# A change to a kernel

A Trainium2 kernel in raw Bass. Each change is traced through the code before it is run; then its result is given, and at the end why.

## The inputs

From the reference program:

~~~python
D_MODEL = 1024
BATCH = 1
SEQ = 256
DEPTH = 2
CHUNK = 64
EPS = 1e-6
N_BRANCHES = 2
D_CONV = D_MODEL
CONV_KERNEL = 31
D_POOL = D_MODEL
POOL_WINDOWS = (2, 4, 8, 16)
N_POOL_GROUPS = len(POOL_WINDOWS)
POOL_GROUP = D_POOL // N_POOL_GROUPS
D_IN = 2 * D_CONV + D_POOL + N_BRANCHES * D_MODEL
N_MOD = 6
PEER_HEADS = 8
PEER_NKEYS = 128
PEER_EXPERTS = PEER_NKEYS * PEER_NKEYS
PEER_DKEY = 256
PEER_DHALF = PEER_DKEY // 2
PEER_TOPK = 16
PEER_BLOCK = 128
kernel_name = "hybrid_gated_conv_pool_peer_encoder"
_drawn_inputs = setup_inputs
def setup_inputs(seed: int = 0) -> dict:
    key = jax.random.key(seed)
    ks = jax.random.split(key, 24)
    f32 = jnp.float32
    L, D = DEPTH, D_MODEL
    nrm = lambda k, shape, s: jax.random.normal(k, shape, f32) * s
    return {
        "x": nrm(ks[0], (BATCH, SEQ, D), 1.0),
        "c": nrm(ks[1], (BATCH, D), 1.0),
        "ada_w": nrm(ks[2], (L, D, N_MOD * D), 0.5 * D ** -0.5),
        "ada_b": nrm(ks[3], (L, N_MOD * D), 0.02),
        "norm1_g": 1.0 + nrm(ks[4], (L, D), 0.05),
        "w_in": nrm(ks[5], (L, D, D_IN), D ** -0.5),
        "b_in": nrm(ks[6], (L, D_IN), 0.02),
        "conv_w": nrm(ks[7], (L, CONV_KERNEL, D_CONV), CONV_KERNEL ** -0.5),
        "conv_b": nrm(ks[8], (L, D_CONV), 0.02),
        "conv_ln_g": 1.0 + nrm(ks[9], (L, D_CONV), 0.05),
        "conv_ln_b": nrm(ks[10], (L, D_CONV), 0.02),
        "w_conv_out": nrm(ks[11], (L, D_CONV, D), D_CONV ** -0.5),
        "pool_w": nrm(ks[12], (L, N_POOL_GROUPS, POOL_GROUP, POOL_GROUP), POOL_GROUP ** -0.5),
        "pool_scale": 0.5 + nrm(ks[13], (L, D_POOL), 0.1),
        "w_out": nrm(ks[14], (L, D, D), D ** -0.5),
        "b_out": nrm(ks[15], (L, D), 0.02),
        "norm2_g": 1.0 + nrm(ks[16], (L, D), 0.05),
        "peer_wq": nrm(ks[17], (L, D, PEER_HEADS * PEER_DKEY), D ** -0.5),
        "peer_keys": nrm(ks[18], (L, PEER_HEADS, 2, PEER_NKEYS, PEER_DHALF), PEER_DHALF ** -0.5),
        "peer_u": nrm(ks[19], (L, PEER_EXPERTS, D), D ** -0.5),
        "peer_v": nrm(ks[20], (L, PEER_EXPERTS, D), 1.0),
        "final_g": 1.0 + nrm(ks[21], (D,), 0.05),
    }
def setup_inputs(seed=0):
    import zlib
    import numpy as np
    out = dict(_drawn_inputs(seed))
    spreads = {}
    factors = {'b_in': 3.423, 'conv_b': 2.781, 'conv_ln_b': 3.377}
    for name, (base, spread) in spreads.items():
        noise = np.random.default_rng([zlib.crc32(name.encode()), seed]).standard_normal(out[name].shape)
        drawn = base * np.exp(spread * noise) if base else spread * noise
        out[name] = __import__('jax').numpy.asarray(drawn.astype(out[name].dtype))
    for name, factor in factors.items():
        out[name] = (out[name] * factor).astype(out[name].dtype)
    return out
~~~

## The kernel

This version passes the check below. Parts that the changes do not touch are left out, as marked.

~~~python
import numpy as np
import concourse.bass as bass
from concourse import mybir
from concourse.alu_op_type import AluOpType as ALU
from contextlib import ExitStack
F32 = mybir.dt.float32
F32R = mybir.dt.float32r
U32 = mybir.dt.uint32
ACT = mybir.ActivationFunctionType
AX = mybir.AxisListType
P = 128
D = 1024
T = 256
DEPTH = 2
KD = D // P
# ... lines 16 to 23 left out
TOPK = 16
CHUNKS = NKEYS
EPS = 1e-6
NEG = -3.0e38
SLOTS = 4
SLOT = 2048
SEC = 1024
NB = SEC // SLOTS
# ... lines 32 to 40 stand in the diff
S_V = S_U + USECS
N_SEC = S_V + USECS
V_N1, V_BIN, V_CB, V_LG, V_LB, V_PS, V_BO, V_N2 = 0, 8, 48, 56, 64, 72, 80, 88
ROWS_A = 96
V_ADAB, V_C, V_FG = ROWS_A, ROWS_A + 48, ROWS_A + 56
ROWS_B = 64
NVEC = ROWS_A + ROWS_B
M_SH1, M_SC1, M_G1, M_SH2, M_SC2, M_G2 = (KD * i for i in range(6))
TG = 4
NTG = T // TG
def build(nc, x, c, ada_w, ada_b, norm1_g, w_in, b_in, conv_w, conv_b, conv_ln_g, conv_ln_b, w_conv_out,
          pool_w, pool_scale, w_out, b_out, norm2_g, peer_wq, peer_keys, peer_u, peer_v, final_g, out):
    ctx = ExitStack()
    with ctx:
        def sb(name, shape, dt=F32, stack=ctx):
            return stack.enter_context(nc.sbuf_tensor(name, shape, dt))
        def sem(name):
            return ctx.enter_context(nc.semaphore(name))
        ring = sb("ring", [P, SLOTS, SLOT])
        x_t = sb("x_t", [P, KD, T])
        ident = sb("ident", [P, P])
        mean_w = sb("mean_w", [P, P])
        iota = sb("iota", [P, P])
# ... lines 64 to 75 stand in the diff
        sq = sb("sq", [P, KD, T], stack=mix)
        scaled = sb("scaled", [P, KD, T], stack=mix)
        u_pad = sb("u_pad", [P, KD, PADC + T], stack=mix)
        conv = sb("conv", [P, KD, T], stack=mix)
        p_pad = sb("p_pad", [P, KD, PADP + T], stack=mix)
        win_a = sb("win_a", [P, KD, PADP + T], stack=mix)
        win_b = sb("win_b", [P, KD, PADP + T], stack=mix)
        gates_q = sb("gates_q", [P, HP, T], stack=mix)
        gate_a, gate_b, q_t = gates_q[:, 0:KD, :], gates_q[:, KD:2 * KD, :], gates_q
        pool_out = sb("pool_out", [P, KD, T], stack=mix)
        val_y = sb("val_y", [P, KD, T], stack=mix)
# ... lines 87 to 97 left out
        st_lo = sb("st_lo", [P, 2, D], F32R)
        idx_t = sb("idx_t", [P, 3, T])
        part = ExitStack()
        h_hi = sb("h_hi", [P, KD, T], F32R, stack=part)
        h_lo = sb("h_lo", [P, KD, T], F32R, stack=part)
# ... lines 103 to 108 stand in the diff
        def tail(at, n, dt=F32):
            v = gs[:, R0 + at:R0 + at + n]
            return v if dt is F32 else v.bitcast(dt)
        scores = tail(0, TT * HP * P)
        B0 = TT * HP * P
        top_v = tail(B0, 512)
        top_i = tail(B0 + 512, 512)
        logits = tail(B0 + 1024, 256)
        picks = tail(B0 + 1280, 768)
        cand = tail(B0 + 2048, 256)
        cand2 = tail(B0 + 2304, 256)
        pick_hot = tail(B0 + 2560, 256)
        pick_hot2 = tail(B0 + 2816, 256)
        work = tail(B0 + 3072, P)
        work2 = tail(B0 + 3200, P)
        best_v = tail(B0 + 3328, TOPK)
        best_i = tail(B0 + 3344, TOPK, U32)
        pos = tail(B0 + 3360, TOPK, U32)
        pos_f = tail(B0 + 3376, TOPK)
# ... lines 128 to 132 left out
        ring_full = [sem(f"ring_full{s}") for s in range(SLOTS)]
        slot_read = [sem(f"slot_read{s}") for s in range(SLOTS)]
# ... lines 135 to 137 left out
        out_done = sem("out_done")
        consts_ready = sem("consts_ready")
        start_mm = sem("start_mm")
        vecs_ready = sem("vecs_ready")
        c_ready = sem("c_ready")
# ... lines 143 to 148 stand in the diff
        root_ready = sem("root_ready")
        scaled_ready = sem("scaled_ready")
        h_ready = sem("h_ready")
        h_lo_ready = sem("h_lo_ready")
        z_out = sem("z_out")
# ... lines 154 to 158 left out
        pool_mm = sem("pool_mm")
# ... lines 160 to 162 left out
        q_out = sem("q_out")
# ... lines 164 to 170 left out
        s_act = sem("s_act")
        logits_ready = sem("logits_ready")
        expo_ready = sem("expo_ready")
        picks_ready = sem("picks_ready")
# ... lines 175 to 180 stand in the diff
        v_hi_ready = sem("v_hi_ready")
        v_lo_ready = sem("v_lo_ready")
        pv_mm = sem("pv_mm")
        o_a = sem("o_a")
# ... lines 185 to 189 left out
        ada_v, in_v, co_v, wo_v, wq_v = (kview(w) for w in (ada_w, w_in, w_conv_out, w_out, peer_wq))
# ... lines 191 to 194 left out
        def slot_done(eng, s, l, section, i=0):
            eng.wait_ge(slot_read[s], (l * N_SEC + i) + (section + 2))
        passed = sem("passed")
        def wait_alone(eng, semaphore, value):
            eng.wait_ge(semaphore, value)
            eng.sem_inc(passed, 1)
        block = ctx.enter_context(nc.Block())
        @block.sync
# ... lines 203 to 214 stand in the diff
            def experts(l, w):
# ... lines 216 to 223 stand in the diff
                stream(l, S_U, USECS, experts(l, u_v))
                stream(l, S_V, USECS, experts(l, v_v))
            sp.wait_ge(fin_ready, 2)
            sp.dma_start(out[0].rearrange("(a p) d -> p a d", p=P), o_sb).then_inc(out_done, 16)
            sp.wait_ge(out_done, 16)
        @block.gpsimd
        def _(pool):
# ... lines 231 to 235 left out
            pool.iota(iota[:, :], pattern=[[1, P]], base=0, channel_multiplier=0,
                      allow_small_or_imprecise_dtypes=True)
            pool.drain()
            pool.affine_select(out=ident[:, :], in_=ident[:, :], compare_op=ALU.not_equal, fill=1.0,
                               base=0, pattern=[[-1, P]], channel_multiplier=1).then_inc(consts_ready, 1)
            with pool.Fori(0, DEPTH) as l:
                wait_alone(pool, x_ready, l * 2 + 1)
                pool.memset(p_pad[:, :, 0:PADP], 0.0)
                wait_alone(pool, z_out, l * (N_IN * KD) + (KD + 3 * KD))
                pool.drain()
                def window(dst, src, g, lo, shift):
                    k = 2 * g
                    end = PADP + T
                    pool.tensor_tensor(dst[:, k:KD, lo:end], src[:, k:KD, lo:end],
                                       src[:, k:KD, lo - shift:end - shift], ALU.add)
                    pool.drain()
# ... lines 252 to 255 left out
                for g, w in enumerate(WINDOWS):
                    v = (win_a, win_b)[g % 2][:, 2 * g:2 * g + 2, PADP:PADP + T]
                    pool.tensor_scalar(v[:, :, w - 1:T], v[:, :, w - 1:T], 1.0 / w, None, ALU.mult)
                    pool.tensor_tensor(v[:, :, 0:w - 1], v[:, :, 0:w - 1],
                                       inv_n[:, 0:w - 1].unsqueeze(1).broadcast_to([P, 2, w - 1]), ALU.mult)
                pool.drain()
                for g, w in enumerate(WINDOWS):
                    v = (win_a, win_b)[g % 2][:, 2 * g:2 * g + 2, PADP:PADP + T]
                    last = pool.tensor_tensor(v, v,
                                              p_pad[:, 2 * g:2 * g + 2, PADP:PADP + T], ALU.subtract)
                last.then_inc(pooled_ready, 1)
# ... lines 267 to 281 stand in the diff
                at = 0
                for w, n in ((norm1_g, 8), (b_in, 40), (conv_b, 8), (conv_ln_g, 8), (conv_ln_b, 8),
                             (pool_scale, 8), (b_out, 8), (norm2_g, 8)):
                    act.dma_start(rows[at:at + n, 2 * l, :], w[l].rearrange("(r p) -> r p", p=P)).then_inc(rows_in, 16)
                    at += n
                act.dma_start(rows[0:48, 2 * l + 1, :], ada_b[l].rearrange("(r p) -> r p", p=P)).then_inc(rows_in, 16)
# ... lines 288 to 294 stand in the diff
            act.activation(c_act[:, :], vecs[:, V_C:V_C + KD], ACT.Silu).then_inc(c_ready, 1)
            def norm_root(l, n, per):
# ... lines 297 to 302 stand in the diff
                    act.dma_start(cw_n[:, i, :], cw_v[l, 124 * i:124 * i + 124, :]).then_inc(small_in, 16)
                for i in range(2):
                    act.dma_start(keys_n[:, KD * i:KD * (i + 1), :],
# ... lines 306 to 324 stand in the diff
                act.activation(root[:, :], ps[:, 6, 0:T], ACT.Sqrt, bias=eps[:, 0:1]).then_inc(root_ready, 1)
                for k in range(KD):
# ... lines 327 to 332 stand in the diff
                    act.activation(scaled[:, j, :], ps[:, j, 0:T], ACT.Identity, bias=g1b[:, j:j + 1],
                                   scale=mod[:, M_G1 + j:M_G1 + j + 1]).then_inc(res_ready, 1)
                act.wait_ge(x_ready, l * 2 + 2)
                norm_root(l, 3, 3)
                for k in range(KD):
                    act.wait_ge(scaled_ready, l * (3 * KD) + (2 * KD + k + 1))
                    act.activation(h[:, k, :], scaled[:, k, :], ACT.Identity, bias=mod[:, M_SH2 + k:M_SH2 + k + 1])
                    act.activation(h_hi[:, k, :], scaled[:, k, :], ACT.Identity,
                                   bias=mod[:, M_SH2 + k:M_SH2 + k + 1]).then_inc(h_ready, 1)
                for j in range(HP):
                    if j % 2 == 0:
                        slot_done(act, j % KD // 2, l, S_Q + j // KD)
                    act.activation(q_t[:, j, :], ps[:, j % KD, 0:T], ACT.Copy).then_inc(q_out, 1)
                act.wait_ge(score_mm, l * TT + 2)
                act.activation(scores[:, HP * P:2 * HP * P].rearrange("p (b n) -> p b n", n=512),
                               ps[:, 4:8, :], ACT.Copy).then_inc(score_a, 1)
                def round_u(sec, n):
                    sec, n = sec + n // CSEC, n % CSEC
                    cc, b = sec * CSEC + n, n % 2
                    if b == 0:
                        act.wait_ge(ut_mm, (l * (CHUNKS // 2) + sec * (CSEC // 2)) + (n // 2 + 1))
                    else:
                        slot_done(act, n // CPS, l, S_U, sec)
                    act.wait_ge(s_mm, (l * CHUNKS + cc) + 1)
                    act.activation(st_hi[:, b, :].rearrange("p (a n) -> p a n", a=2),
                                   ps[:, 2 * b:2 * b + 2, :], ACT.Copy).then_inc(ut_hi, 1)
                def gelu(cc, b):
                    act.wait_ge(s_mm, (l * CHUNKS + cc) + 3)
                    act.activation(gs[:, bass.ds(cc * T, T)], ps[:, 4 + b, 0:T], ACT.Gelu).then_inc(s_act, 1)
# ... lines 362 to 367 left out
                with act.Fori(0, 10) as i:
                    u_section(i)
                act.wait_ge(logits_ready, l + 1)
                act.activation(expo, shifted, ACT.Exp).then_inc(expo_ready, 1)
# ... lines 372 to 377 stand in the diff
                        b = n % 2
                        if n % CPS == 0:
                            act.wait_ge(ring_full[n // CPS], (l * N_SEC + i) * 16 + (S_V + 1) * 16)
                        act.wait_ge(pv_mm, (l * CHUNKS + i * CSEC) + (n + 1))
                        act.activation(st_hi[:, b, :], ring[:, n // CPS, b * D:(b + 1) * D], ACT.Copy)
                        act.activation(p_hi[:, b, :], gs[:, bass.ds(i * (CSEC * T) + n * T, T)],
                                       ACT.Copy).then_inc(v_hi_ready, 1)
                act.wait_ge(pv_mm, l * CHUNKS + (CHUNKS + 2))
                act.activation(o_sb[:, 0, :].rearrange("p (a n) -> p a n", a=2), ps[:, 0:2, :], ACT.Copy).then_inc(o_a, 1)
# ... lines 387 to 389 left out
            act.activation(o_sb[:, 0, :].rearrange("p (a n) -> p a n", a=2), ps[:, 0:2, :], ACT.Copy).then_inc(fin_ready, 1)
        @block.vector
        def _(dve):
            dve.sem_inc(ut_lo, 2)
            dve.sem_inc(w_used, 2)
# ... lines 395 to 401 left out
            def norm_scale(l, n, gain):
                dve.wait_ge(root_ready, n)
                dve.reciprocal(rs[:, :], root[:, :])
                dve.drain()
                for k in range(KD):
                    dve.scalar_tensor_tensor(scaled[:, k, :], x_t[:, k, :], gain(k), rs[:, :], ALU.mult,
                                             ALU.mult).then_inc(scaled_ready, 1)
            with dve.Fori(0, DEPTH) as l:
                dve.wait_ge(x_ready, l * 2 + 1)
                dve.tensor_copy(lv[:, :], vecs[:, bass.ds(l * NVEC, NVEC)])
                dve.memset(u_pad[:, :, 0:PADC], 0.0)
                dve.wait_ge(setup_mm, l + 1)
# ... lines 414 to 425 stand in the diff
                    dve.wait_ge(z_out, l * (N_IN * KD) + (KD + KD + j + 1))
                    dve.tensor_tensor(u_pad[:, j, PADC:PADC + T], val_y[:, j, :], sq[:, j, :], ALU.mult)
                dve.drain()
                for k in range(KD):
                    dve.tensor_scalar(conv[:, k, :], u_pad[:, k, 0:T], cw[:, k:k + 1],
                                      lv[:, V_CB + k:V_CB + k + 1], ALU.mult, ALU.add)
                with dve.Fori(1, TAPS) as tap:
                    dve.drain()
                    for k in range(KD):
# ... lines 435 to 440 stand in the diff
                for j in range(KD):
                    dve.wait_ge(pool_mm, l * KD + (j + 1))
                    dve.scalar_tensor_tensor(pool_out[:, j, :], ps[:, j // 2, (j % 2) * T:(j % 2 + 1) * T],
                                             lv[:, V_PS + j:V_PS + j + 1], gate_b[:, j, :], ALU.mult,
                                             ALU.mult).then_inc(pool_ready, 1)
                dve.wait_ge(root_ready, l * 3 + 2)
                dve.reciprocal(rs[:, :], root[:, :])
                dve.drain()
                for k in range(KD):
                    dve.tensor_tensor(scaled[:, k, :], conv[:, k, :], rs[:, :], ALU.mult).then_inc(scaled_ready, 1)
                for j in range(KD):
                    if j % 2 == 0:
                        slot_done(dve, j // 2, l, S_CO)
                    dve.tensor_tensor(val_y[:, j, :], ps[:, j, 0:T], gate_a[:, j, :], ALU.mult)
                dve.drain()
                dve.tensor_tensor(val_y[:, :, :], val_y[:, :, :], pool_out[:, :, :], ALU.add).then_inc(y_ready, 1)
                for j in range(KD):
                    dve.wait_ge(res_ready, l * KD + (j + 1))
                    last = dve.tensor_tensor(x_t[:, j, :], x_t[:, j, :], scaled[:, j, :], ALU.add)
                last.then_inc(x_ready, 1)
                norm_scale(l, l * 3 + 3, lambda k: amp[:, 1, k:k + 1])
                for k in range(KD):
                    dve.wait_ge(h_ready, l * (2 * KD) + (KD + k + 1))
                    last = dve.tensor_tensor(h_lo[:, k, :], h[:, k, :], h_hi[:, k, :].bitcast(F32), ALU.subtract)
# ... lines 465 to 468 left out
                def rest_u(cc, b):
                    dve.wait_ge(ut_hi, (l * CHUNKS + cc) + 3)
                    dve.tensor_tensor(st_lo[:, b, :].rearrange("p (a n) -> p a n", a=2), ps[:, 2 * b:2 * b + 2, :],
                                      st_hi[:, b, :].bitcast(F32).rearrange("p (a n) -> p a n", a=2),
                                      ALU.subtract).then_inc(ut_lo, 1)
                def top16(values, spare, n_idx):
                    dve.max(best_v[:, 0:8], values)
                    dve.drain()
                    dve.match_replace(out=spare, in_to_replace=best_v[:, 0:8], in_values=values, imm_value=NEG)
                    dve.max_index(n_idx[:, 0:8], best_v[:, 0:8], values)
                    dve.drain()
                    dve.max(best_v[:, 8:16], spare)
                    dve.drain()
                    dve.max_index(n_idx[:, 8:16], best_v[:, 8:16], spare)
                    dve.drain()
                with dve.Fori(0, 4) as i:
                    for n in range(CSEC):
                        rest_u(i * CSEC + n, n % 2)
                        dve.tensor_copy(work, scores[:, bass.ds(i * (CSEC * P) + n * P, P)])
                        dve.drain()
                        top16(work, work2, best_i)
# ... lines 490 to 501 stand in the diff
                                top_v[:, bass.ds(at + TOPK, TOPK)].unsqueeze(1).broadcast_to([P, TOPK, TOPK]), ALU.add)
                            dve.drain()
# ... lines 504 to 533 stand in the diff
                dve.reciprocal(total_r, total)
                dve.drain()
# ... lines 536 to 545 stand in the diff
                with dve.Fori(12, USECS) as i:
                    for n in range(CSEC):
                        rest_u(i * CSEC + n, n % 2)
                def hot_rows(g, b):
                    for k in range(TG):
                        t = g * TG + k
                        last = dve.tensor_scalar(hot1[:, b, k, :], iota[:, :], idx_t[:, 0, bass.ds(t, 1)],
                                                 idx_t[:, 2, bass.ds(t, 1)], ALU.is_equal, ALU.mult)
                    last.then_inc(hot1_ready, 1)
                def weigh(g, b):
                    dve.wait_ge(w_mm, (l * NTG + g) + 3)
                    acts = gs[:, :].rearrange("p (c t) -> p t c", t=T)[:, bass.ds(g * TG, TG), :]
                    dve.tensor_tensor(acts, acts, ps[:, b, :].rearrange("p (t c) -> p t c", t=TG),
                                      ALU.mult).then_inc(w_used, 1)
# ... lines 560 to 562 left out
                with dve.Fori(0, NTG // 2 - 1) as i:
# ... lines 564 to 566 left out
                for b in range(2):
                    weigh(NTG - 2 + b, b)
                dve.drain()
                with dve.Fori(0, USECS) as i:
                    for n in range(CSEC):
                        b = n % 2
                        dve.wait_ge(v_hi_ready, (l * CHUNKS + i * CSEC) + (n + 1))
                        v = dve.tensor_tensor(st_lo[:, b, :], ring[:, n // CPS, b * D:(b + 1) * D],
                                              st_hi[:, b, :].bitcast(F32), ALU.subtract)
                        if b == CPS - 1:
                            v.then_inc(slot_read[n // CPS], 1)
                        dve.tensor_tensor(p_lo[:, b, :], gs[:, bass.ds(i * (CSEC * T) + n * T, T)],
                                          p_hi[:, b, :].bitcast(F32), ALU.subtract).then_inc(v_lo_ready, 1)
# ... lines 580 to 582 left out
                for k in range(KD):
                    last = dve.scalar_tensor_tensor(x_t[:, k, :], ps[:, 4 + k // 2, (k % 2) * T:(k % 2 + 1) * T],
                                                    mod[:, M_G2 + k:M_G2 + k + 1], x_t[:, k, :], ALU.mult, ALU.add)
# ... lines 586 to 590 left out
        def _(pe):
            for s in range(SLOTS):
                pe.sem_inc(slot_read[s], 1)
            pe.sem_inc(s_mm, 2)
            pe.sem_inc(w_mm, 2)
            pe.sem_inc(pv_mm, 2)
# ... lines 597 to 603 left out
            xin = val_y[:, :, :].rearrange("p (a k) t -> p a (k t)", a=TT)
            def to_channels(src):
                for k in range(KD):
                    for a in range(TT):
                        last = pe.transpose(ps[:, 4 + k // 2, (k % 2) * T + a * P:(k % 2) * T + (a + 1) * P],
                                            src[:, a, k * P:(k + 1) * P], ident[:, :])
# ... lines 610 to 612 left out
            def mean_of(src, bank):
                for k in range(KD):
                    last = pe.matmul(ps[:, bank, 0:T], mean_w[:, :], src[:, k, :], start=(k == 0), stop=(k == KD - 1))
                return last
            def section(l, first, i, src, before=None):
                for j in range(KD):
                    s, half = j // 2, j % 2
                    if half == 0:
                        pe.wait_ge(ring_full[s], (l * N_SEC + i) * 16 + (first + 1) * 16)
                    if before:
                        before(j)
                    for k in range(KD):
                        last = pe.matmul(ps[:, j, 0:T], ring[:, s, k * NB + half * P:k * NB + (half + 1) * P],
# ... lines 626 to 631 stand in the diff
                for j in range(HP):
                    pe.transpose(ps[:, j // 4, (j % 4) * P:(j % 4 + 1) * P], keys_n[:, j, :], ident[:, :])
                for i in range(2):
                    last = pe.transpose(ps[:, 4, i * 124:(i + 1) * 124], cw_n[:, i, :], ident[0:124, 0:124])
# ... lines 636 to 657 stand in the diff
                    g, half = j // 2, j % 2
                    for k in range(2):
                        last = pe.matmul(ps[:, j // 2, half * T:(half + 1) * T],
                                         pw[:, 2 * g + k, half * P:(half + 1) * P],
                                         (win_a, win_b)[g % 2][:, 2 * g + k, PADP:PADP + T],
                                         start=(k == 0), stop=(k == 1))
                    last.then_inc(pool_mm, 1)
                pe.wait_ge(conv_ready, l + 1)
                mean_of(conv, 7).then_inc(cen_mm, 1)
                pe.wait_ge(sq_ready, l * 3 + 2)
                mean_of(sq, 6).then_inc(mean_mm, 1)
                pe.wait_ge(pool_ready, l * KD + KD)
                pe.wait_ge(conv_act, l * KD + KD)
                section(l, S_CO, 0, conv)
                pe.wait_ge(y_ready, l + 1)
                section(l, S_OUT, 0, val_y)
# ... lines 674 to 676 left out
                with pe.Fori(0, N_Q) as i:
                    section(l, S_Q, i, h, lambda j: pe.wait_ge(q_out, (l * HP + i * KD) + (j + 1)))
                pe.wait_ge(q_out, l * HP + (HP + KD))
                for a in range(TT):
                    for j in range(HP):
                        last = pe.matmul(ps[:, 4 * a + j // 4, (j % 4) * P:(j % 4 + 1) * P],
                                         q_t[:, j, a * P:(a + 1) * P], keys_t[:, j, :], start=True, stop=True)
# ... lines 684 to 687 left out
                def turn_u(sec, n):
                    sec, n = sec + n // CSEC, n % CSEC
                    cc, b, s = sec * CSEC + n, n % 2, n // CPS
                    if n % CPS == 0:
                        pe.wait_ge(ring_full[s], (l * N_SEC + sec) * 16 + (S_U + 1) * 16)
                    pe.wait_ge(ut_hi, (l * CHUNKS + cc) + 1)
                    pe.wait_ge(ut_lo, (l * CHUNKS + cc) + 1)
                    for k in range(KD):
                        last = pe.transpose(ps[:, 2 * b + k // 4, (k % 4) * P:(k % 4 + 1) * P],
                                            ring[:, s, b * D + k * P:b * D + (k + 1) * P], ident[:, :])
                    last.then_inc(slot_read[s] if b == CPS - 1 else ut_mm, 1)
# ... lines 699 to 716 left out
                with pe.Fori(0, 12) as i:
                    u_section(i)
                pe.wait_ge(picks_ready, l + 1)
                for a in range(3):
                    for t in range(TT):
                        last = pe.transpose(ps[:, 6 + a // 2, (a % 2) * T + t * P:(a % 2) * T + (t + 1) * P],
                                            picks[:, a * T + t * P:a * T + (t + 1) * P], ident[:, :])
                last.then_inc(picks_mm, 1)
                with pe.Fori(12, USECS - 1) as i:
                    u_section(i)
                u_section(USECS - 1, last=True)
                with pe.Fori(0, NTG // 2) as i:
# ... lines 729 to 735 stand in the diff
                        last.then_inc(w_mm, 1)
                pe.wait_ge(w_used, l * NTG + (NTG + 2))
                def v_section(i, first=False, final=False):
                    for n in range(CSEC):
                        b = n % 2
                        start, stop = first and n == 0, final and n == CSEC - 1
# ... lines 742 to 755 left out
                v_section(0, first=True)
                with pe.Fori(1, USECS - 1) as i:
# ... lines 758 to 764 left out
            for k in range(KD):
                pe.wait_ge(scaled_ready, DEPTH * 3 * KD + k + 1)
                for a in range(TT):
                    last = pe.transpose(ps[:, 2 * a + k // 4, (k % 4) * P:(k % 4 + 1) * P],
                                        scaled[:, k, a * P:(a + 1) * P], ident[:, :])
# ... lines 770 to 786 left out
~~~

## The check

Each version is built for the chip and then run in the instruction-level simulator with its race detector on. The run must end, and the outputs must be finite and agree with the reference within bounds. A version can fail by a data race, a semaphore race, a deadlock, NaN or inf, wrong values, a read of memory that it has not written, or a refusal by the build. The simulator fills memory that was never written with NaN and refuses most reads of bytes that still belong to an earlier tile.

## Change 1, to the kernel above

~~~diff
--- before.py
+++ after.py
@@ -32,9 +32,10 @@
 CPS = 2
 CSEC = SLOTS * CPS
 USECS = CHUNKS // CSEC
-S_ADA, N_ADA = 0, 6
-S_IN, N_IN = S_ADA + N_ADA, 5
-S_CO = S_IN + N_IN
+N_ADA, N_IN = 6, 5
+S_ADA = (0, 1, 4, 6, 8, 10)
+S_IN = (2, 3, 5, 7, 9)
+S_CO = N_ADA + N_IN
 S_OUT = S_CO + 1
 S_Q, N_Q = S_OUT + 1, 2
 S_U = S_Q + N_Q
@@ -64,12 +65,12 @@
         vecs = sb("vecs", [P, DEPTH * NVEC])
         lv = sb("lv", [P, NVEC])
         c_act = sb("c_act", [P, KD])
+        mod_raw = sb("mod_raw", [P, 6 * KD])
         mod = sb("mod", [P, 6 * KD])
         amp = sb("amp", [P, 2, KD])
         g1b = sb("g1b", [P, KD])
         inv_n = sb("inv_n", [P, PADP])
         eps = sb("eps", [P, 1])
-        own_i2 = sb("own_i2", [P, 2 * TG])
         ps = ctx.enter_context(nc.psum_tensor("ps", [P, 8, 512], F32))
         mix = ExitStack()
         h = sb("h", [P, KD, T], stack=mix)
@@ -103,6 +104,7 @@
         part.close()
         hot1 = sb("hot1", [P, 2, TG, P])
         hot2 = sb("hot2", [P, 2, TG, P])
+        away = sb("away", [P, 2, TG, P])
         p_hi = sb("p_hi", [P, 2, T], F32R)
         p_lo = sb("p_lo", [P, 2, T], F32R)
         R0 = 96 * T
@@ -143,6 +145,7 @@
         x_ready = sem("x_ready")
         setup_mm = sem("setup_mm")
         setup_ready = sem("setup_ready")
+        ada_out = sem("ada_out")
         mod_ready = sem("mod_ready")
         sq_ready = sem("sq_ready")
         mean_mm = sem("mean_mm")
@@ -175,6 +178,7 @@
         picks_mm = sem("picks_mm")
         idx_ready = sem("idx_ready")
         hot1_ready = sem("hot1_ready")
+        away_ready = sem("away_ready")
         hot2_ready = sem("hot2_ready")
         w_mm = sem("w_mm")
         w_used = sem("w_used")
@@ -203,12 +207,13 @@
         def _(sp):
             sp.dma_start(val_y[:, :, :].rearrange("p (a k) t -> p a (k t)", a=TT),
                          x[0].rearrange("(a p) d -> p a d", p=P)).then_inc(x_in, 16)
+            def load(l, first, i, s, dst, src):
+                sp.wait_ge(slot_read[s], (l * N_SEC + i) + (first + 1))
+                sp.dma_start(dst, src).then_inc(ring_full[s], 16)
             def stream(l, first, count, source):
                 with sp.Fori(0, count) as i:
                     for s in range(SLOTS):
-                        sp.wait_ge(slot_read[s], (l * N_SEC + i) + (first + 1))
-                        dst, src = source(i, s)
-                        sp.dma_start(dst, src).then_inc(ring_full[s], 16)
+                        load(l, first, i, s, *source(i, s))
             def columns(l, w):
                 return lambda i, s: (ring[:, s, :].rearrange("p (k n) -> p k n", k=KD),
                                      w[l, :, :, bass.ds(i * SEC + s * NB, NB)])
@@ -216,8 +221,15 @@
                 return lambda i, s: (ring[:, s, :].rearrange("p (c d) -> p c d", c=CPS),
                                      w[l, :, bass.ds(i * CSEC + s * CPS, CPS), :])
             with sp.Fori(0, DEPTH) as l:
-                stream(l, S_ADA, N_ADA, columns(l, ada_v))
-                stream(l, S_IN, N_IN, columns(l, in_v))
+                stream(l, S_ADA[0], 2, columns(l, ada_v))
+                stream(l, S_IN[0], 2, columns(l, in_v))
+                with sp.Fori(0, 3) as i:
+                    for s in range(SLOTS):
+                        load(l, S_ADA[2], i * 2, s, *columns(l, ada_v)(i + 2, s))
+                    for s in range(SLOTS):
+                        load(l, S_IN[2], i * 2, s, *columns(l, in_v)(i + 2, s))
+                for s in range(SLOTS):
+                    load(l, S_ADA[5], 0, s, *columns(l, ada_v)(5, s))
                 stream(l, S_CO, 1, columns(l, co_v))
                 stream(l, S_OUT, 1, columns(l, wo_v))
                 stream(l, S_Q, N_Q, columns(l, wq_v))
@@ -267,15 +279,12 @@
                 pool.wait_ge(idx_ready, l + 1)
                 wait_alone(pool, s_mm, l * CHUNKS + (CHUNKS + 2))
                 with pool.Fori(0, NTG // 2) as i:
-                    pool.drain()
-                    pool.tensor_copy(own_i2[:, :], idx_t[:, 1, bass.ds(i * (2 * TG), 2 * TG)])
-                    pool.drain()
                     for b in range(2):
-                        wait_alone(pool, w_mm, (l * NTG + i * 2) + (b + 1))
-                        for k in range(TG):
-                            last = pool.tensor_scalar(hot2[:, b, k, :], iota[:, :],
-                                                      own_i2[:, b * TG + k:b * TG + k + 1], None, ALU.is_equal)
-                        last.then_inc(hot2_ready, 1)
+                        pool.wait_ge(hot2_ready, (l * NTG + i * 2) + (b + 1))
+                        pool.tensor_tensor(
+                            away[:, b, :, :], iota[:, :].unsqueeze(1).broadcast_to([P, TG, P]),
+                            idx_t[:, 1, bass.ds(i * (2 * TG) + b * TG, TG)].unsqueeze(2).broadcast_to([P, TG, P]),
+                            ALU.subtract).then_inc(away_ready, 1)
         @block.scalar
         def _(act):
             for l in range(DEPTH):
@@ -288,7 +297,9 @@
                 act.dma_start(rows[48:56, 2 * l + 1, :], c[0].rearrange("(r p) -> r p", p=P)).then_inc(rows_in, 16)
                 act.dma_start(rows[56:64, 2 * l + 1, :], final_g.rearrange("(r p) -> r p", p=P)).then_inc(rows_in, 16)
             act.sem_inc(z_out, KD)
+            act.sem_inc(ada_out, 1)
             act.sem_inc(q_out, KD)
+            act.sem_inc(hot2_ready, 2)
             act.sem_inc(s_act, 2)
             act.sem_inc(ut_hi, 2)
             act.wait_ge(vecs_ready, 1)
@@ -297,6 +308,9 @@
                 act.activation(sq[:, :, :], x_t[:, :, :], ACT.Square).then_inc(sq_ready, 1)
                 act.wait_ge(mean_mm, l * per + n)
                 act.activation(root[:, :], ps[:, 6, 0:T], ACT.Sqrt, bias=eps[:, 0:1]).then_inc(root_ready, 1)
+            def take_ada(l, a):
+                slot_done(act, SLOTS - 1, l, S_ADA[a])
+                act.activation(mod_raw[:, a * KD:(a + 1) * KD], ps[:, 7, T:T + KD], ACT.Copy).then_inc(ada_out, 1)
             with act.Fori(0, DEPTH) as l:
                 act.wait_ge(x_ready, l * 2 + 1)
                 for i in range(2):
@@ -306,19 +320,24 @@
                                   keys_v[l, :, KD * i:KD * (i + 1), :]).then_inc(small_in, 16)
                 act.dma_start(pw[:, :, :], pw_v[l]).then_inc(small_in, 16)
                 norm_root(l, 1, 3)
-                act.wait_ge(mod_ready, l + 1)
+                for a in range(2):
+                    take_ada(l, a)
+                act.wait_ge(mod_ready, l * 2 + 1)
                 for k in range(KD):
                     act.wait_ge(scaled_ready, l * (3 * KD) + (k + 1))
                     act.activation(h[:, k, :], scaled[:, k, :], ACT.Identity,
                                    bias=mod[:, M_SH1 + k:M_SH1 + k + 1]).then_inc(h_ready, 1)
                 for i, (dst, func) in enumerate(((val_y, ACT.Identity), (sq, ACT.Sigmoid), (p_pad, ACT.Identity),
                                                  (gate_a, ACT.Sigmoid), (gate_b, ACT.Sigmoid))):
+                    if i >= 2:
+                        take_ada(l, i)
                     for j in range(KD):
                         if j % 2 == 0:
-                            slot_done(act, j // 2, l, S_IN + i)
+                            slot_done(act, j // 2, l, S_IN[i])
                         o = dst[:, j, PADP:PADP + T] if i == 2 else dst[:, j, :]
                         act.activation(o, ps[:, j, 0:T], func,
                                        bias=lv[:, V_BIN + i * KD + j:V_BIN + i * KD + j + 1]).then_inc(z_out, 1)
+                take_ada(l, 5)
                 act.wait_ge(cen_ready, l + 1)
                 act.activation(sq[:, :, :], conv[:, :, :], ACT.Square).then_inc(sq_ready, 1)
                 act.wait_ge(mean_mm, l * 3 + 2)
@@ -327,6 +346,7 @@
                     act.wait_ge(scaled_ready, l * (3 * KD) + (KD + k + 1))
                     act.activation(conv[:, k, :], scaled[:, k, :], ACT.Silu, bias=lv[:, V_LB + k:V_LB + k + 1],
                                    scale=lv[:, V_LG + k:V_LG + k + 1]).then_inc(conv_act, 1)
+                act.wait_ge(mod_ready, l * 2 + 2)
                 for j in range(KD):
                     if j % 2 == 0:
                         slot_done(act, j // 2, l, S_OUT)
@@ -372,6 +392,14 @@
                 with act.Fori(10, USECS - 1) as i:
                     u_section(i)
                 u_section(USECS - 1, last=True)
+                with act.Fori(0, NTG // 2) as i:
+                    for b in range(2):
+                        act.wait_ge(away_ready, (l * NTG + i * 2) + (b + 1))
+                        act.activation(away[:, b, :, :], away[:, b, :, :], ACT.Abs)
+                        act.drain()
+                        act.wait_ge(w_mm, (l * NTG + i * 2) + (b + 1))
+                        act.activation(hot2[:, b, :, :], away[:, b, :, :], ACT.Relu, bias=1.0,
+                                       scale=-1.0).then_inc(hot2_ready, 1)
                 act.wait_ge(w_used, l * NTG + (NTG + 2))
                 with act.Fori(0, USECS) as i:
                     for n in range(CSEC):
@@ -414,12 +442,11 @@
                 dve.tensor_copy(keys_t[:, :, :].rearrange("p (b c) n -> p b (c n)", c=4), ps[:, 0:4, :])
                 dve.tensor_copy(cw[:, :], ps[:, 4, 0:2 * 124]).then_inc(setup_ready, 1)
                 dve.drain()
-                slot_done(dve, SLOTS - 1, l, S_ADA + N_ADA - 1)
-                dve.tensor_tensor(mod[:, :], ps[:, 5, 0:6 * KD], lv[:, V_ADAB:V_ADAB + 6 * KD], ALU.add)
-                dve.drain()
-                for n, (sc, g) in enumerate(((M_SC1, V_N1), (M_SC2, V_N2))):
-                    dve.scalar_tensor_tensor(amp[:, n, :], mod[:, sc:sc + KD], 1.0, lv[:, g:g + KD], ALU.add, ALU.mult)
-                dve.tensor_tensor(g1b[:, :], mod[:, M_G1:M_G1 + KD], lv[:, V_BO:V_BO + KD], ALU.mult).then_inc(mod_ready, 1)
+                dve.wait_ge(ada_out, l * N_ADA + 3)
+                dve.tensor_tensor(mod[:, 0:2 * KD], mod_raw[:, 0:2 * KD], lv[:, V_ADAB:V_ADAB + 2 * KD], ALU.add)
+                dve.drain()
+                dve.scalar_tensor_tensor(amp[:, 0, :], mod[:, M_SC1:M_SC1 + KD], 1.0, lv[:, V_N1:V_N1 + KD], ALU.add,
+                                         ALU.mult).then_inc(mod_ready, 1)
                 dve.drain()
                 norm_scale(l, l * 3 + 1, lambda k: amp[:, 0, k:k + 1])
                 for j in range(KD):
@@ -435,6 +462,11 @@
                         dve.scalar_tensor_tensor(conv[:, k, :], u_pad[:, k, bass.ds(tap, T)],
                                                  cw[:, bass.ds(tap * KD + k, 1)], conv[:, k, :], ALU.mult, ALU.add)
                 dve.drain().then_inc(conv_ready, 1)
+                dve.wait_ge(ada_out, l * N_ADA + (N_ADA + 1))
+                dve.tensor_tensor(mod[:, 2 * KD:], mod_raw[:, 2 * KD:], lv[:, V_ADAB + 2 * KD:V_ADAB + 6 * KD], ALU.add)
+                dve.drain()
+                dve.scalar_tensor_tensor(amp[:, 1, :], mod[:, M_SC2:M_SC2 + KD], 1.0, lv[:, V_N2:V_N2 + KD], ALU.add, ALU.mult)
+                dve.tensor_tensor(g1b[:, :], mod[:, M_G1:M_G1 + KD], lv[:, V_BO:V_BO + KD], ALU.mult).then_inc(mod_ready, 1)
                 dve.wait_ge(cen_mm, l + 1)
                 dve.tensor_tensor(conv[:, :, :], conv[:, :, :], ps[:, 7, 0:T].unsqueeze(1).broadcast_to([P, KD, T]),
                                   ALU.subtract).then_inc(cen_ready, 1)
@@ -490,12 +522,12 @@
                         dve.tensor_copy(top_v[:, bass.ds(i * (CSEC * TOPK) + n * TOPK, TOPK)], best_v)
                         dve.tensor_copy(top_i[:, bass.ds(i * (CSEC * TOPK) + n * TOPK, TOPK)], best_i)
                 dve.drain()
-                with dve.Fori(0, 4) as i:
-                    for n in range(CSEC):
-                        rest_u((i * CSEC + 4 * CSEC) + n, n % 2)
-                        at = i * (CSEC * TOPK) + (n // 2) * 2 * TOPK
-                        th = i * (CSEC // 2 * TOPK) + (n // 2) * TOPK
-                        if n % 2 == 0:
+                with dve.Fori(0, 8) as i:
+                    for n in range(6):
+                        rest_u(i * 6 + (4 * CSEC + n), n % 2)
+                        at = i * (4 * TOPK) + (n // 3) * 2 * TOPK
+                        th = i * (2 * TOPK) + (n // 3) * TOPK
+                        if n % 3 == 0:
                             dve.tensor_tensor(
                                 cand.rearrange("p (i j) -> p i j", i=TOPK),
                                 top_v[:, bass.ds(at, TOPK)].unsqueeze(2).broadcast_to([P, TOPK, TOPK]),
@@ -504,30 +536,30 @@
                             top16(cand, cand2, best_i)
                             dve.tensor_copy(logits[:, bass.ds(th, TOPK)], best_v)
                         else:
-                            for half, (a, op) in enumerate(((4, ALU.logical_shift_right), (TOPK - 1, ALU.bitwise_and))):
-                                dve.tensor_scalar(pos, best_i, a, None, op)
-                                dve.drain()
-                                dve.tensor_copy(pos_f, pos)
-                                dve.drain()
-                                hot = pick_hot.rearrange("p (k j) -> p k j", k=TOPK)
-                                hot_b = pick_hot2.rearrange("p (k j) -> p k j", k=TOPK)
-                                dve.tensor_tensor(hot, pos_f.unsqueeze(2).broadcast_to([P, TOPK, TOPK]),
-                                                  iota[:, 0:TOPK].unsqueeze(1).broadcast_to([P, TOPK, TOPK]), ALU.is_equal)
-                                dve.drain()
-                                dve.tensor_tensor(hot_b, hot, top_i[:, bass.ds(at + half * TOPK, TOPK)].unsqueeze(1)
-                                                  .broadcast_to([P, TOPK, TOPK]), ALU.mult)
-                                dve.drain()
-                                dve.tensor_reduce(picks[:, bass.ds(th + half * T, TOPK)], hot_b, axis=AX.X, op=ALU.add)
+                            half = n % 3 - 1
+                            a, op = ((4, ALU.logical_shift_right), (TOPK - 1, ALU.bitwise_and))[half]
+                            dve.tensor_scalar(pos, best_i, a, None, op)
+                            dve.drain()
+                            dve.tensor_copy(pos_f, pos)
+                            dve.drain()
+                            hot = pick_hot.rearrange("p (k j) -> p k j", k=TOPK)
+                            hot_b = pick_hot2.rearrange("p (k j) -> p k j", k=TOPK)
+                            dve.tensor_tensor(hot, pos_f.unsqueeze(2).broadcast_to([P, TOPK, TOPK]),
+                                              iota[:, 0:TOPK].unsqueeze(1).broadcast_to([P, TOPK, TOPK]), ALU.is_equal)
+                            dve.drain()
+                            dve.tensor_tensor(hot_b, hot, top_i[:, bass.ds(at + half * TOPK, TOPK)].unsqueeze(1)
+                                              .broadcast_to([P, TOPK, TOPK]), ALU.mult)
+                            dve.drain()
+                            dve.tensor_reduce(picks[:, bass.ds(th + half * T, TOPK)], hot_b, axis=AX.X, op=ALU.add)
                 dve.drain()
                 by_head = dict(k=TOPK)
                 dve.tensor_tensor(shifted.rearrange("p (g k) -> p g k", **by_head),
                                   logits.rearrange("p (g k) -> p g k", **by_head),
                                   logits.rearrange("p (g k) -> p g k", **by_head)[:, :, 0:1].broadcast_to(
                                       [P, TT * HEADS, TOPK]), ALU.subtract).then_inc(logits_ready, 1)
-                with dve.Fori(8, 10) as i:
-                    for n in range(CSEC):
-                        rest_u(i * CSEC + n, n % 2)
-                rest_u(10 * CSEC, 0)
+                with dve.Fori(0, CSEC // 2) as i:
+                    for n in range(2):
+                        rest_u(i * 2 + (10 * CSEC + n), n)
                 dve.wait_ge(expo_ready, l + 1)
                 dve.tensor_reduce(total, expo.rearrange("p (g k) -> p g k", **by_head), axis=AX.X, op=ALU.add)
                 dve.drain()
@@ -536,10 +568,9 @@
                 dve.tensor_tensor(picks[:, 2 * T:3 * T].rearrange("p (g k) -> p g k", **by_head),
                                   expo.rearrange("p (g k) -> p g k", **by_head),
                                   total_r.unsqueeze(2).broadcast_to([P, TT * HEADS, TOPK]), ALU.mult).then_inc(picks_ready, 1)
-                for n in range(1, CSEC):
-                    rest_u(10 * CSEC + n, n % 2)
-                for n in range(CSEC):
-                    rest_u(11 * CSEC + n, n % 2)
+                with dve.Fori(0, CSEC // 2) as i:
+                    for n in range(2):
+                        rest_u(i * 2 + (11 * CSEC + n), n)
                 dve.wait_ge(picks_mm, l + 1)
                 dve.tensor_copy(idx_t[:, 0:2, :], ps[:, 6, :].rearrange("p (a t) -> p a t", a=2))
                 dve.tensor_copy(idx_t[:, 2, :], ps[:, 7, 0:T]).then_inc(idx_ready, 1)
@@ -626,6 +657,18 @@
                                          src[:, k, :], start=(k == 0), stop=(k == KD - 1))
                     if half:
                         last.then_inc(slot_read[s], 1)
+            def ada(l, first, i, done):
+                pe.wait_ge(ada_out, (l * N_ADA + done) + 1)
+                for j in range(KD):
+                    s, half = j // 2, j % 2
+                    if half == 0:
+                        pe.wait_ge(ring_full[s], (l * N_SEC + i) * 16 + (first + 1) * 16)
+                    for k in range(KD):
+                        last = pe.matmul(ps[:, 7, T + j:T + j + 1],
+                                         ring[:, s, k * NB + half * P:k * NB + (half + 1) * P],
+                                         c_act[:, k:k + 1], start=(k == 0), stop=(k == KD - 1))
+                    if half:
+                        last.then_inc(slot_read[s], 1)
             with pe.Fori(0, DEPTH) as l:
                 pe.wait_ge(x_ready, l * 2 + 1)
                 pe.wait_ge(small_in, l * (5 * 16) + 5 * 16)
@@ -636,22 +679,18 @@
                 last.then_inc(setup_mm, 1)
                 pe.wait_ge(sq_ready, l * 3 + 1)
                 mean_of(sq, 6).then_inc(mean_mm, 1)
-                with pe.Fori(0, N_ADA) as i:
-                    for j in range(KD):
-                        s, half = j // 2, j % 2
-                        if half == 0:
-                            pe.wait_ge(ring_full[s], (l * N_SEC + i) * 16 + (S_ADA + 1) * 16)
-                        for k in range(KD):
-                            last = pe.matmul(ps[:, 5, bass.ds(i * KD + j, 1)],
-                                             ring[:, s, k * NB + half * P:k * NB + (half + 1) * P],
-                                             c_act[:, k:k + 1], start=(k == 0), stop=(k == KD - 1))
-                        if half:
-                            last.then_inc(slot_read[s], 1)
+                with pe.Fori(0, 2) as i:
+                    ada(l, S_ADA[0], i, i)
                 pe.wait_ge(setup_ready, l + 1)
                 wait_alone(pe, h_ready, l * (2 * KD) + KD)
-                with pe.Fori(0, N_IN) as i:
-                    section(l, S_IN, i, h,
-                            lambda j: pe.wait_ge(z_out, (l * (N_IN * KD) + i * KD) + (j + 1)))
+                def z_section(i, first, turn):
+                    section(l, first, turn, h, lambda j: pe.wait_ge(z_out, (l * (N_IN * KD) + i * KD) + (j + 1)))
+                with pe.Fori(0, 2) as i:
+                    z_section(i, S_IN[0], i)
+                with pe.Fori(0, 3) as i:
+                    ada(l, S_ADA[2], i * 2, i + 2)
+                    z_section(i + 2, S_IN[2], i * 2)
+                ada(l, S_ADA[5], 0, 5)
                 pe.wait_ge(pooled_ready, l + 1)
                 pe.wait_ge(z_out, l * (N_IN * KD) + (N_IN * KD + KD))
                 for j in range(KD):
@@ -729,7 +768,7 @@
                     for b in range(2):
                         pe.wait_ge(w_used, (l * NTG + i * 2) + (b + 1))
                         pe.wait_ge(hot1_ready, (l * NTG + i * 2) + (b + 1))
-                        pe.wait_ge(hot2_ready, (l * NTG + i * 2) + (b + 1))
+                        pe.wait_ge(hot2_ready, (l * NTG + i * 2) + (b + 3))
                         for k in range(TG):
                             last = pe.matmul(ps[:, b, k * P:(k + 1) * P], hot2[:, b, k, :], hot1[:, b, k, :],
                                              start=True, stop=True)
~~~

### Trace

**1. Hunks in order.**
- Constants: `S_ADA` and `S_IN` become tuples of ring turns; `S_CO` is still 11.
- SBUF: `mod_raw` in, `own_i2` out, `away` added after `part.close()`.
- Semaphores: `ada_out` and `away_ready` added.
- SP: loads alternate ada and in sections.
- Pool: writes `away` in place of `hot2`.
- ACT: initial increments, `take_ada` (bank 7, columns T..T+7), split `mod_ready`, Abs and Relu into `hot2`.
- DVE: `mod` in two parts; top-k loop 8 x 6; tail loops regrouped.
- PE: `ada` into bank 7; `hot2_ready` threshold +3.

**2. Ring turns.** Do producer and consumers agree? SP issues ada0, ada1 at 0, 1; in0, in1 at 2, 3; then for i=0,1,2 ada at 4, 6, 8 and in at 5, 7, 9; ada5 at 10. PE runs the same order, and `first + i` with `i * 2` gives the same numbers. For turn 6, SP waits `slot_read >= 7`: the initial 1 plus six turns. PE waits `ring_full >= 7*16`. ACT's `slot_done(..., S_ADA[3])` wants 8, reached when PE finishes turn 6. Turn 11 is `S_CO`. The numbering agrees.

**3. `ada_out` cycle.** It starts at 1. `ada` with done=0 needs 1; done=1 needs 2, so take 0 has finished; done=5 needs 6, five takes. Layer 1 begins at 7 and needs 7. DVE waits 3 after two takes and 7 after six. Could ACT be held before a take that PE needs? Takes 0 and 1 follow `norm_root`, whose mean matmul PE issues before any ada. Take 2 precedes ACT's third z section, and PE issues ada2 before that section; ada3 needs take 2, which needs only turn 4. Take 5 precedes `cen_ready`, while PE's ada5 follows z section 4, whose `z_out` waits need only earlier ACT work. No cycle.

**4. Bank 7.** Ada uses columns 256..263, z output 7 uses 0..255. The bytes are disjoint. Does `start=True` damage a sum? PE finishes all k of each output before the next start, and the Trainium skill's PSUM page says the flag clears bits, not data, so completed columns keep their values.

The harder question is bank collision. After z section 1, PE may start ada2 while ACT reads `ps[:, 7, 0:T]`; ada2 waits only for takes 0 and 1 and its ring slot. That page says two engines in one bank and quadrant collide on silicon even at disjoint columns, so this is a real exposure. The printed passing kernel has such an overlap too: PE writes pool half j=1 into bank 0 with no wait while DVE, released by `pool_mm`, reads half j=0 of bank 0. That version passes the same check, which suggests disjoint columns are not reported there; the risk stays on the list.

Same-byte order: take a reads after slot 3 of that turn, PE rewrites after `ada_out`. At layer start `x_ready` precedes ada.

**5. `mod` split.** `mod_raw[0:16]` is written by takes 0 and 1 before the wait of 3. DVE adds, drains, forms `amp[0]`, increments `mod_ready` to `l*2+1`. ACT's `M_SH1` bias reads columns 0..7, written. `amp[1]`, `g1b` and the rest follow six takes; ACT waits `l*2+2` before using `g1b` and `M_G1`, and `M_SH2` comes later. A drain stands between `mod[:, 2 * KD:]` and its readers on DVE. Layer 1's takes overwrite `mod_raw` after ACT has seen layer 0's `mod_ready`. Layer 1's `mod` writes follow DVE's `h_ready` and `res_ready` waits for ACT's old reads. All bytes are written before use.

**6. Space.** hot1, hot2 and away are 4096 bytes each, p_hi and p_lo 2048 each: 16384, exactly `h_hi` plus `h_lo`. Outside, +192 -32 = +160 bytes. Adding what is visible: ring 32768, x_t 8192, three [P,P] 1536, vecs 1280, lv 640, small tensors about 580, gs (128*256*4) 131072 by its use, st_hi and st_lo 16384, idx_t 3072, the part region 16384: about 211908 of about 212,800. Lines 87-97 are left out, so the total is not final; roughly 1 KB of room remains by this sum.

**7. `away` aliasing.** It lies at 8..12 KiB, over `h_lo`. Pool waits `s_mm >= l*CHUNKS + 130` before its first write, so every matmul reading `h_lo` is done. `p_hi` and `p_lo` move up but are written still later. In layer 1 DVE rewrites `h_lo` after `w_mm`, itself after `hot2_ready`, so ACT's reads of `away` have ended.

**8. `away`/`hot2` handshake.** `hot2_ready` starts at 2. Pool for group g waits g+1: g=0 and g=1 pass, g=2 needs 3, hence group 0's Relu finished. ACT waits `away_ready >= g+1`, does Abs, drains, waits `w_mm >= g+1` (initial 2, so group g-2's matmuls are done), then Relu. PE waits `hot2_ready >= g+3`, group g's Relu. At g=63 PE wants 66; layer 1's g=0 wants 67. Only ACT increments it. The new `tensor_tensor` reads SBUF only, so Pool is allowed. Values: relu(1-|d|) is 1 at d=0 and 0 for other integers. `bias=1.0` is an immediate; the Trainium skill lists Abs and Relu as filler in every table set. ACT waits `w_used` only after this loop, so PE and DVE are fed.

The removed drains guarded `own_i2`, now gone. `idx_t` is complete at `idx_ready`.

**9. Top-k loops.** Rests: 0..31, then 32 + 6i + n up to 79, then 80..87, then 88..95, then section 12 on. No chunk is skipped and parity stays n%2. Pair offsets: i=7, n=3 gives at = 480, th = 240, the last of the `TT * HEADS` = 16 groups. `best_i` from n%3=0 survives for halves 0 and 1; drains separate each reuse of `pos`, `hot`, `hot_b`.

Does the later `logits_ready` deadlock? ACT finishes section 9 before waiting, needing rests through 79, all done before logits. Even a two-chunk lookahead needs only `ut_lo` 82, which is 2+80. Rests 80..87 come after logits, when ACT can run Exp and section 10. PE waits `picks_ready` after section 11; DVE issues it before 88..95 and waits `picks_mm` after them. It closes.

**10. Weighing.** No ordering or value fault was found. The riskiest access is ada in bank 7 beside z reads; `ada_out` closes the same-byte case, and disjoint-column overlap is the remaining doubt, with the tight SBUF total second. A pass is forecast.

Verdict before the run: it passes the check (chance of passing: 80 in 100).

### Result

The version failed with a data race.

~~~text
PsumBankConflict: PSUM bank conflict (core 0): Activation READ(ps) and the earlier PE WRITE(ps) both use PSUM bank 7, partitions 0-31, and nothing orders them: the earlier instruction is PE instruction #312 and engine Activation is only synchronized with PE instructions through #302.
Prior Instruction I-3166 :  PE Matmult out=[dt.float32@ps_set+3841:[[4096, 128], [1, 1]]] in=[dt.float32@c_act_set+1:[[8, 128], [1, 1]], dt.float32@ring_set+384:[[8192, 128], [1, 128]]] start_tensor_calc=False stop_tensor_calc=False tile_size=(128, 128) tile_position=(0, 0) 
Current Instruction I-737 : ACT Activation out=[dt.float32@sq_set+1792:[[2048, 128], [1, 256]]] in=[dt.float32@ps_set+3584:[[4096, 128], [1, 256]], dt.float32@lv_set+23:[[160, 128], [1, 1]], 1, 0] func=ActivationFunctionType.Sigmoid  update:S[z_out]++1
~~~

## Trying a fix

Step 4 found it: PE's 3841 is bank 7, column 257 (`ada`, j=1); Activation reads 3584, bank 7, column 0, into `sq` output 7. Unguarded too: ada 3 to 5 against z reads, and takes 2 to 5 against z output 7 or `mean_of(conv, 7)`.

~~~diff
--- before.py
+++ after.py
@@ -685,10 +685,16 @@
                 wait_alone(pe, h_ready, l * (2 * KD) + KD)
                 def z_section(i, first, turn):
-                    section(l, first, turn, h, lambda j: pe.wait_ge(z_out, (l * (N_IN * KD) + i * KD) + (j + 1)))
+                    def before(j):
+                        pe.wait_ge(z_out, (l * (N_IN * KD) + i * KD) + (j + 1))
+                        if j == KD - 1:
+                            pe.wait_ge(ada_out, (l * N_ADA + i) + 2)
+                    section(l, first, turn, h, before)
                 with pe.Fori(0, 2) as i:
                     z_section(i, S_IN[0], i)
                 with pe.Fori(0, 3) as i:
+                    pe.wait_ge(z_out, (l * (N_IN * KD) + i * KD) + (2 * KD + KD))
                     ada(l, S_ADA[2], i * 2, i + 2)
                     z_section(i + 2, S_IN[2], i * 2)
+                pe.wait_ge(z_out, l * (N_IN * KD) + (N_IN * KD + KD))
                 ada(l, S_ADA[5], 0, 5)
                 pe.wait_ge(pooled_ready, l + 1)
@@ -703,4 +709,5 @@
                     last.then_inc(pool_mm, 1)
                 pe.wait_ge(conv_ready, l + 1)
+                pe.wait_ge(ada_out, l * N_ADA + (N_ADA + 1))
                 mean_of(conv, 7).then_inc(cen_mm, 1)
                 pe.wait_ge(sq_ready, l * 3 + 2)
~~~

In layer 0, ada 2 waits for `z_out` 24, the initial 8 plus two sections; ada 5 waits for 48. Output 7 of section 2 waits for `ada_out` 4, and `mean_of(conv, 7)` for 7. Each awaited ACT step needs only PE work issued earlier, so no cycle appears. No bytes or increments are added. The remaining risk is a fault later in the run, in the `away` handshake, which this message could have hidden. Chance of passing: 82 in 100.

The patched version passed the check.

The run confirms that bank 7 is ordered well enough for the check; the patched version was not run on a chip. The patch cures the fault. It gives up the overlap of ada 2 to 5 with ACT's z reads, and of z output 7 with takes 2 to 4. The failing run reported only ada 2, so the waits before output 7, ada 5 and `mean_of(conv, 7)` are not proven by a run of their own.

## Why change 1 failed

The rule goes by bank and 32-partition quadrant, not bytes; it is the Trainium skill's PSUM page that gives it, with error 1004 and mostly wrong reads. A chip run is therefore harmed if the two accesses overlap in time (not run).

In the passing kernel ada used bank 5 and finished before any z section. DVE's read of it preceded `mod_ready`, which ACT awaited before the `h_ready` increments that PE needed.

The trace in hindsight. Step 4 named the exact exposure, cited the rule, then set it aside: "That version passes the same check, which suggests disjoint columns are not reported there". The example was false. DVE is not released by `pool_mm` alone: `dve.wait_ge(cen_mm, l + 1)` stands earlier on DVE, and PE issues `mean_of(conv, 7).then_inc(cen_mm, 1)` after every pool matmul. So that pair was ordered and set no precedent. Step 10 repeated the error with "No ordering or value fault was found"; step 4's remark on the same-byte case is true, but the bank rule does not depend on bytes.

Step 4 also missed the opposite direction. Section 2's j=7 matmul waits `z_out` only through section 1's outputs, so it can meet take 2's read, and sections 3 and 4 repeat this. `mean_of(conv, 7)` waits `conv_ready` and z outputs, not take 5. The patched version orders these pairs by waits on `ada_out`.

The recounted ring turns, semaphore values and loop chunks in steps 2, 3, 8 and 9 hold.

To carry over. When matmul output moves into a PSUM bank that another engine reads or writes, look for waits, direct or through other engines, that order the two engines' accesses to the same bank and 32-partition quadrant, even at disjoint columns. Before citing passing code as an unordered precedent, check earlier waits on the same queue.
